# A change to a kernel

A Trainium2 kernel in Tile. Each change is traced through the code before it is run; then its result is given, and at the end why.

## The inputs

From the reference program:

~~~python
D_MODEL = 2048
BATCH = 1
SEQ = 512
DEPTH = 1
HEAD_DIM = 64
HEADS_PER_MIXER = 8
N_MIXERS = 4
MIX_WIDTH = N_MIXERS * HEADS_PER_MIXER * HEAD_DIM
D_FF = 4 * D_MODEL
QBLK = 128
EPS = 1e-6
NEG = -1e30
BIG = 1e30
N_BUCKETS = 32
MAX_EXACT = 16
MAX_DISTANCE = 4096
N_BIAS_HEADS = 3 * HEADS_PER_MIXER
NSA_KV_GROUPS = 2
NSA_Q_PER_GROUP = HEADS_PER_MIXER // NSA_KV_GROUPS
NSA_KV_WIDTH = NSA_KV_GROUPS * HEAD_DIM
NSA_CMP_LEN = 32
NSA_CMP_STRIDE = 16
NSA_CMP_HIDDEN = 256
NSA_SEL_LEN = 64
NSA_TOP_N = 16
NSA_WINDOW = 512
MOBA_BLOCK = 256
MOBA_TOPK = 3
LONGNET_PATTERNS = ((128, 1), (512, 4), (2048, 16))
GW = HEADS_PER_MIXER * HEAD_DIM
PROJ_SIZES = (
    GW, NSA_KV_WIDTH, NSA_KV_WIDTH, NSA_KV_WIDTH, NSA_KV_WIDTH, NSA_KV_WIDTH, NSA_KV_WIDTH, 3 * HEADS_PER_MIXER,
    GW, GW, GW,
    GW, GW, GW, HEADS_PER_MIXER,
    GW, GW, GW,
)
PROJ_WIDTH = 5920
kernel_name = "hybrid_nsa_moba_fox_longnet_block"
_drawn_inputs = setup_inputs
def setup_inputs(seed: int = 0) -> dict:
    key = jax.random.key(seed)
    ks = jax.random.split(key, 17)
    def nrm(k, shape, fan):
        return jax.random.normal(k, shape, jnp.float32) * fan ** -0.5
    def gain(k):
        return 1.0 + 0.05 * jax.random.normal(k, (DEPTH, D_MODEL), jnp.float32)
    cmp_in = NSA_CMP_LEN * HEAD_DIM
    return {
        "x": jax.random.normal(ks[0], (BATCH, SEQ, D_MODEL), jnp.float32),
        "w_in": nrm(ks[1], (DEPTH, D_MODEL, PROJ_WIDTH), D_MODEL),
        "w_out": nrm(ks[2], (DEPTH, MIX_WIDTH, D_MODEL), MIX_WIDTH),
        "g_mix_pre": gain(ks[3]),
        "g_mix_post": gain(ks[4]),
        "g_mlp_pre": gain(ks[5]),
        "g_mlp_post": gain(ks[6]),
        "w_up": nrm(ks[7], (DEPTH, D_MODEL, D_FF), D_MODEL),
        "w_down": nrm(ks[8], (DEPTH, D_FF, D_MODEL), D_FF),
        "cmp_pe": 0.1 * jax.random.normal(ks[9], (DEPTH, NSA_CMP_LEN, HEAD_DIM), jnp.float32),
        "phik_w1": nrm(ks[10], (DEPTH, cmp_in, NSA_CMP_HIDDEN), cmp_in),
        "phik_w2": nrm(ks[11], (DEPTH, NSA_CMP_HIDDEN, HEAD_DIM), NSA_CMP_HIDDEN),
        "phiv_w1": nrm(ks[12], (DEPTH, cmp_in, NSA_CMP_HIDDEN), cmp_in),
        "phiv_w2": nrm(ks[13], (DEPTH, NSA_CMP_HIDDEN, HEAD_DIM), NSA_CMP_HIDDEN),
        "fox_bias": 4.0 + 0.5 * jax.random.normal(ks[14], (DEPTH, HEADS_PER_MIXER), jnp.float32),
        "rel_bias": 0.5 * jax.random.normal(ks[15], (N_BUCKETS, N_BIAS_HEADS), jnp.float32),
    }
def setup_inputs(seed=0):
    import zlib
    import numpy as np
    out = dict(_drawn_inputs(seed))
    spreads = {}
    factors = {}
    for name, (base, spread) in spreads.items():
        noise = np.random.default_rng([zlib.crc32(name.encode()), seed]).standard_normal(out[name].shape)
        drawn = base * np.exp(spread * noise) if base else spread * noise
        out[name] = __import__('jax').numpy.asarray(drawn.astype(out[name].dtype))
    for name, factor in factors.items():
        out[name] = (out[name] * factor).astype(out[name].dtype)
    return out
~~~

## The kernel

This version passes the check below. Parts that the changes do not touch are left out, as marked.

~~~python
import math
from contextlib import ExitStack
import numpy as np
import concourse.bass as bass
import concourse.tile as tile
from concourse import mybir
from concourse._compat import with_exitstack
F32 = mybir.dt.float32
F32R = mybir.dt.float32r
AF = mybir.ActivationFunctionType
OP = mybir.AluOpType
T = 512
D = 2048
KT = D // 128
LAST = 11
NB = 32
NT = T // 128
DFF = 8192
PW = 5920
NC_CMP = 31
EPS = 1e-6
NEG = -1e30
QA, KCA, VCA, KSA, VSA, KWA, VWA, GA = 0, 512, 640, 768, 896, 1024, 1152, 1280
QB, KB, VB = 1304, 1816, 2328
QC, KC_, VC_, FC = 2840, 3352, 3864, 4376
QD, KD, VD = 4384, 4896, 5408
P_OFF = (0, 128, 384, 768)
def bcast_rows(ap, n, width):
    return bass.AP(tensor=ap.tensor, offset=ap.offset, ap=[[0, n], [1, width]])
@with_exitstack
def hybrid_block(ctx: ExitStack, tc: tile.TileContext, a, out):
    nc = tc.nc
    PSUM = bass.MemoryType.PSUM
    consts = ctx.enter_context(tc.tile_pool(name="consts", bufs=1, reuse_waits="tile"))
    big = ctx.enter_context(tc.tile_pool(name="big", bufs=1, reuse_waits="tile"))
    ps_ = tc.tile_pool(name="ps", bufs=1, reuse_waits="tile", space=PSUM)
    ps = ps_.__enter__()
    def bank(tag):
        return ps.tile([128, 512], F32, name=tag, tag=tag, bufs={"mm": 3, "sc": 2, "pt": 2, "ov": 1}[tag])
    spread = iter(("mm", "mm", "mm", "sc", "sc") * 100)
    def dram(name, shape):
        return nc.dram_tensor(name, shape, F32, kind="Internal").ap()
    bias_row = dram("bias_row", (24, 640))
    bias_rep = dram("bias_rep", (24, 32, 640))
    negc_d = dram("negc_d", (8, T))
    oTh_d = dram("oTh_d", (KT, 128, T))
    oTl_d = dram("oTl_d", (KT, 128, T))
    x1_d = dram("x1_d", (T, D))
    u_d = dram("u_d", (DFF // 256, 2, 128, 7 * 256))
    x2 = a["x"][0]
# ... lines 51 to 57 left out
    ident = consts.tile([128, 128], F32, name="ident")
# ... lines 59 to 65 left out
    def rstd_of(pool, ms):
        r = pool.tile([128, 1], F32, name="rs_r", tag="rs_r", bufs=2)
        nc.gpsimd.tensor_scalar(r, ms, EPS, None, op0=OP.add)
        nc.gpsimd.tensor_tensor(r, r, half, op=OP.pow)
        return r
    def split(h, l, src):
        nc.scalar.copy(h, src)
        nc.vector.tensor_tensor(l, src, h.bitcast(F32), op=OP.subtract)
    class Weights:
        def __init__(self, name, raw, hl):
            self.raw_pool = tc.tile_pool(name=name + "r", bufs=1, reuse_waits="tile", side="right")
            self.r = self.raw_pool.__enter__()
            self.pool = tc.tile_pool(name=name, bufs=1, reuse_waits="tile", side="right")
            self.p = self.pool.__enter__()
            self.raw, self.hl = raw, hl
            self.extra, self.turn = None, 0
# ... lines 82 to 88 left out
        def load_stat(self, w, col, width=128):
            t = self.r.tile([128, KT, 128], F32, name="raw", tag="raw", bufs=self.raw)
            nc.sync.dma_start(t[:, :, :width], w.rearrange("(k p) n -> p k n", p=128)[:, :, col:col + width])
            return t
        def load_mov(self, w, row, col):
            t = self.r.tile([128, 4, 512], F32, name="raw", tag="raw", bufs=self.raw)
            nc.sync.dma_start(t, w[row:row + 512].rearrange("(k p) n -> p k n", p=128)[:, :, col:col + 512])
            return t
        def pair(self, shape, dtype=F32R):
# ... lines 98 to 101 left out
            return tuple(p.tile(shape, dtype, name=tag, tag=tag, bufs=n) for tag in ("wh", "wl"))
        def split(self, t, shape):
            h, l = self.pair(shape)
            n = shape[1] // 4
            for c in range(4):
                cs = slice(n * c, n * (c + 1))
                split(h[:, cs], l[:, cs], t[:, cs])
            return h, l
        def stat(self, w, col):
            return self.split(self.load_stat(w, col), [128, KT, 128])
        def mov(self, w, row, col):
            return self.split(self.load_mov(w, row, col), [128, 4, 512])
    wa = Weights("wa", 2, 2)
    acth = big.tile([128, KT, T], F32R, name="acth")
    actl = big.tile([128, KT, T], F32R, name="actl")
    def tb(t):
        return slice(128 * t, 128 * (t + 1))
    def transpose_into(h, t, k0, tag="mm"):
        pt = bank(tag)
        for q in range(4):
            nc.tensor.transpose(pt[:, 128 * q:128 * (q + 1)], h[:, 128 * q:128 * (q + 1)], ident)
        split(acth[:, k0:k0 + 4, tb(t)], actl[:, k0:k0 + 4, tb(t)], pt.rearrange("p (k t) -> p k t", k=4))
    VW = 288
    vpool = tc.tile_pool(name="nsav", bufs=1, reuse_waits="tile", side="right")
    vA = vpool.__enter__().tile([128, NT, 4, 128], F32R, name="vA")
    with tc.tile_pool(name="start", bufs=1, reuse_waits="tile") as st:
        xs = []
        wvh = st.tile([128, KT, VW], F32R, name="wvh")
        wvl = st.tile([128, KT, VW], F32R, name="wvl")
        w_in_k = w_in.rearrange("(k p) n -> p k n", p=128)
        def load_x(t):
            xt = st.tile([128, D], F32, name="x", tag="x", bufs=3)
            nc.sync.dma_start(xt, x2[128 * t:128 * (t + 1)])
            xs.append(xt)
        def load_v(c):
            raw = wa.r.tile([128, 4, 512], F32, name="raw", tag="raw", bufs=wa.raw)
            ks_ = slice(4 * c, 4 * c + 4)
            o = 0
            for col, w in ((VSA, 128), (VWA, 128), (GA, 24), (FC, 8)):
                nc.sync.dma_start(raw[:, :, o:o + w], w_in_k[:, ks_, col:col + w])
                o += w
            split(wvh[:, ks_], wvl[:, ks_], raw[:, :, 0:VW])
        gB = st.tile([128, D], F32, name="gB")
        nc.scalar.dma_start(ident, a["c_ident"])
        load_x(0)
        nc.sync.dma_start(gB, bcast_rows(a["g_mix_pre"], 128, D))
        load_v(0)
        load_x(1)
        load_x(2)
        load_v(1)
        load_v(2)
        load_v(3)
        ss = st.tile([128, NT], F32, name="ss")
        junk = st.tile([128, D], mybir.dt.bfloat16, name="junk")
        def mean_square(t):
            nc.scalar.activation(junk, xs[t], AF.Square, scale=D ** -0.5, accum_out=ss[:, t:t + 1])
            return rstd_of(st, ss[:, t:t + 1])
        rs = [mean_square(0)]
        onehot = st.tile([32, 640], F32, name="onehot")
        cadd = st.tile([24, 640], F32, name="cadd")
        rel = st.tile([32, 24], F32, name="rel")
        foxb = st.tile([128, 8], F32, name="foxb")
        nc.scalar.dma_start(foxb, bcast_rows(a["fox_bias"], 128, 8))
        for t in range(NT):
            r = rs[t]
            if t + 1 < NT:
                if t == 0:
                    load_x(3)
                rs.append(mean_square(t + 1))
            for c in range(4):
                cs = slice(512 * c, 512 * (c + 1))
                nc.vector.scalar_tensor_tensor(xs[t][:, cs], xs[t][:, cs], r[:, 0:1], gB[:, cs],
                                               op0=OP.mult, op1=OP.mult)
                transpose_into(xs[t][:, cs], t, 4 * c)
            o = bank("pt")
            for k in range(KT):
                nc.tensor.matmul(o[:, 0:VW], acth[:, k, tb(t)], wvh[:, k], start=(k == 0), stop=False)
                nc.tensor.matmul(o[:, 0:VW], acth[:, k, tb(t)], wvl[:, k], start=False, stop=False)
                nc.tensor.matmul(o[:, 0:VW], actl[:, k, tb(t)], wvh[:, k], start=False, stop=(k == KT - 1))
            split(vA[:, t, :, 0:64], vA[:, t, :, 64:128], o[:, 0:256].rearrange("p (b d) -> p b d", b=4))
            nc.scalar.activation(gates[:, t], o[:, 256:280], AF.Exp, scale=-1.0)
            nc.vector.tensor_tensor(y[:, t], o[:, 280:288], foxb, op=OP.add)
        nc.sync.dma_start(rel, a["rel_bias"])
        nc.sync.dma_start(onehot, a["c_onehot"])
        nc.sync.dma_start(cadd, a["c_add"])
        nc.sync.dma_start(maskd, a["c_mask"])
        nc.sync.dma_start(valid, a["c_valid"])
        row = st.tile([24, 640], F32, name="row")
        for c in range(2):
            pb = bank("sc")
            nc.tensor.matmul(pb[0:24, 0:320], rel, onehot[:, 320 * c:320 * (c + 1)], start=True, stop=True)
            nc.vector.tensor_tensor(row[:, 320 * c:320 * (c + 1)], pb[0:24, 0:320],
                                    cadd[:, 320 * c:320 * (c + 1)], op=OP.add)
# ... lines 195 to 200 left out
    at = attn.__enter__()
# ... lines 202 to 204 left out
        return at.tile([128, NT], F32, name=tag, tag=tag, bufs=3)
    def forget_gates():
# ... lines 207 to 213 left out
        nc.vector.tensor_scalar(n_, y, -1.0, None, op0=OP.mult)
        nc.vector.tensor_tensor(ab, y, n_, op=OP.max)
        nc.scalar.activation(u, ab, AF.Exp, scale=-1.0)
        nc.vector.tensor_scalar(s, u, 2.0, None, op0=OP.add)
        nc.vector.reciprocal(s, s)
        nc.vector.tensor_tensor(s, s, u, op=OP.mult)
        nc.vector.tensor_tensor(s2, s, s, op=OP.mult)
        nc.vector.tensor_scalar(ac, s2, 1.0 / 17.0, None, op0=OP.mult)
        for k in range(7, 0, -1):
            nc.vector.scalar_tensor_tensor(ac, ac, 1.0 / (2 * k + 1), s2, op0=OP.add, op1=OP.mult)
        nc.vector.scalar_tensor_tensor(ac, ac, 1.0, s, op0=OP.add, op1=OP.mult)
        nc.vector.tensor_scalar(n_, n_, 0.0, None, op0=OP.max)
        nc.vector.scalar_tensor_tensor(lf, ac, -2.0, n_, op0=OP.mult, op1=OP.subtract)
        split(lh, ll, lf)
        for _ in range(16):
            yield
        pc = bank("sc")
# ... lines 231 to 235 left out
        nc.scalar.activation(ncT, pc[0:8, :], AF.Copy, scale=-1.0)
# ... lines 237 to 239 left out
        pq = bank("sc")
        for i in range(NT):
            nc.tensor.transpose(pq[:, 8 * i:8 * (i + 1)], ncT[:, tb(i)], ident[0:8, 0:8])
        nc.vector.tensor_scalar(cq, pq[:, 0:32].rearrange("p (t c) -> p t c", t=NT), -1.0, None, op0=OP.mult)
    class Projection:
        before = None
        def __init__(self, col, use, grain):
            self.col, self.use, self.grain = col, use, grain
        def load(self):
            self.raw = wa.load_stat(w_in, self.col)
        def pieces(self):
            self.h, self.l = wa.pair([128, KT, 128])
            for c in range(4):
                cs = slice(4 * c, 4 * c + 4)
                split(self.h[:, cs], self.l[:, cs], self.raw[:, cs])
                yield
        def products(self):
            o = bank("mm")
            n = 0
            for k in range(KT):
                for x, w in ((self.h, acth), (self.h, actl), (self.l, acth)):
                    nc.tensor.matmul(o, x[:, k], w[:, k], start=(n == 0), stop=(n == 3 * KT - 1))
# ... lines 262 to 264 left out
            background.append(self.use(o))
    class Compression:
        before = None
        def __init__(self, blk, w1, half, res, use):
            self.blk, self.w1, self.half, self.res, self.use = blk, w1, half, res, use
        def load(self):
            self.raw = wa.r.tile([128, 8, 256], F32, name="raw", tag="raw", bufs=wa.raw)
            rows = self.w1[0].rearrange("(k p) n -> p k n", p=128)
            nc.sync.dma_start(self.raw, rows[:, 8 * self.half:8 * self.half + 8])
        def pieces(self):
            self.h, self.l = wa.pair([128, 8, 256])
            for c in range(4):
                cs = slice(2 * c, 2 * c + 2)
                split(self.h[:, cs], self.l[:, cs], self.raw[:, cs])
                yield
        def products(self):
            if not self.half:
                self.res.append(bank("sc"))
            hid = self.res[0][0:62, 0:256]
            bh, bl = self.blk[self.half]
            for k in range(8):
                b = slice(62 * k, 62 * (k + 1))
                first, last = self.half == 0 and k == 0, self.half == 1 and k == 7
                nc.tensor.matmul(hid, bh[:, b], self.h[:, k], start=first, stop=False)
# ... lines 289 to 292 left out
            if self.half:
                hs = at.tile([128, T], F32, name="hs", tag="M", bufs=3)
                nc.vector.tensor_copy(hs[0:62, 0:256], hid)
                background.append(self.gelu(hs))
        def gelu(self, hs):
            for _ in range(5):
                yield
            hT_ = bank("sc")
            for hh in range(2):
                nc.tensor.transpose(hT_[:, 62 * hh:62 * (hh + 1)], hs[0:62, 128 * hh:128 * (hh + 1)],
                                    ident[0:62, 0:62])
# ... lines 304 to 306 left out
            nc.gpsimd.tensor_tensor(z_, x_, x_, op=OP.mult)
            nc.gpsimd.tensor_scalar(z_, z_, 0.044715, 1.0, op0=OP.mult, op1=OP.add)
            nc.gpsimd.tensor_tensor(z_, z_, x_, op=OP.mult)
            nc.scalar.activation(e_, z_, AF.Exp, scale=-2.0 * math.sqrt(2.0 / math.pi))
# ... lines 311 to 314 left out
            nc.gpsimd.tensor_tensor(g_[:, :, :, 0:NC_CMP], x_.rearrange("p (h g c) -> p h g c", h=2, g=2),
                                    e_.rearrange("p (h g c) -> p h g c", h=2, g=2), op=OP.mult)
# ... lines 317 to 319 left out
    def halves(h):
        return slice(64 * h, 64 * h + 64), slice(64 - 64 * h, 128 - 64 * h)
    def use_q(res):
        def use(o):
            for h in range(2):
                own, oth = halves(h)
                q = at.tile([128, T], F32R, name="q", tag="q", bufs=4)
                nc.scalar.activation(q[own], o[own], AF.Copy, scale=0.125)
                nc.vector.scalar_tensor_tensor(q[oth], o[own], 0.125, q[own].bitcast(F32),
                                               op0=OP.mult, op1=OP.subtract)
                res.append(q)
                yield
        return use
    def use_k(res, pool, tag, bufs, o=0):
        def use(x):
            for h in range(2):
# ... lines 336 to 342 left out
                res.append((kh, kl))
        return use
    class Values:
# ... lines 346 to 350 left out
        def get(self):
            if self.v is None:
                pt = bank("pt")
                for j in range(NT):
                    nc.tensor.transpose(pt[:, tb(j)], self.vt[:, tb(j)], ident)
                self.v = at.tile([128, NT, 2, 128], F32R, name="v", tag="v", bufs=2)
                split(self.v[:, :, :, 0:64], self.v[:, :, :, 64:128], pt.rearrange("p (j h d) -> p j h d", j=NT, h=2))
            return self.v
    class Toeplitz:
        def __init__(self, h):
            self.h, self.m = h, None
# ... lines 362 to 372 left out
    class Forget:
        def __init__(self, h):
            self.h, self.fb = h, None
        def fetch(self):
# ... lines 377 to 379 left out
            nc.sync.dma_start(nck, bcast_rows(negc_d[self.h:self.h + 1], 128, T))
            self.fb = fox.tile([128, 1280], F32, name="fb", tag="fb", bufs=2)
            for i in range(NT):
                n = 128 * i
                v = self.dense(i)
                nc.scalar.activation(v, nck[:, 0:n + 128], AF.Identity, bias=cq[:, i, self.h:self.h + 1], scale=1.0)
# ... lines 386 to 388 left out
    class Output:
        def __init__(self, kt):
            self.kt, self.oT = kt, None
        def add(self, ov, h):
# ... lines 393 to 397 left out
            if h:
# ... lines 399 to 405 left out
                else:
                    split(acth[:, self.kt], actl[:, self.kt], self.oT)
    class Head:
        def __init__(self, q, k, v, hv, bias, out, h, first=True, last=True, gate=None, blocks=None):
            self.q, self.k, self.v, self.hv, self.bias, self.gate, self.blocks = q, k, v, hv, bias, gate, blocks
            self.out, self.h, self.first, self.last = out, h, first, last
            self.done = False
        def fetch(self):
            self.bias.fetch()
        def exps(self, mx):
            nm, z = small("nm"), small("z")
            nc.vector.tensor_scalar(nm, mx, -1.0, None, op0=OP.mult)
            for i in range(NT):
                nc.scalar.activation(self.views[i], self.views[i], AF.Exp, bias=nm[:, i:i + 1], scale=1.0,
                                     accum_out=z[:, i:i + 1])
            return z
        def norm(self, z):
            rz = small("rz")
            nc.vector.reciprocal(rz, z)
            if self.gate is not None:
                nc.vector.tensor_tensor(rz, rz, self.gate, op=OP.mult)
            return rz
        def phase1(self):
# ... lines 429 to 433 left out
            for i in range(NT):
                n = 128 * (i + 1)
                sc = bank("sc")
                parts = [(0, i, slice(0, o + n))] if i < NT - 1 else [(0, i, slice(o, o + n))]
                d = o if i < NT - 1 else 0
                if o and i == 0:
                    parts.append((o + n, NT - 1, slice(0, o)))
                for at_, j, cols in parts:
                    w = cols.stop - cols.start
                    nc.tensor.matmul(sc[:, at_:at_ + w], self.q[:, tb(j)], kh[:, cols], start=True, stop=False)
                    nc.tensor.matmul(sc[:, at_:at_ + w], self.q[:, tb(j)], kl[:, cols], start=False, stop=True)
                nc.vector.tensor_tensor_reduce(out=self.views[i], in0=sc[:, d:d + n], in1=self.bias.dense(i),
                                               scale=1.0, scalar=-3e38, op0=OP.add, op1=OP.max,
                                               accum_out=mx[:, i:i + 1])
                if o and i < NT - 1:
                    self.blocks.take(i, sc[:, 0:o])
                if o and i == 0:
                    self.blocks.take(NT - 1, sc[:, o + n:o + n + o])
# ... lines 452 to 455 left out
            for i in range(NT):
                if i == 0:
                    nc.scalar.activation(self.views[i], self.views[i], AF.Copy, scale=rz[:, i:i + 1])
                    continue
                nc.vector.tensor_scalar(self.views[i], self.views[i], rz[:, i:i + 1], None, op0=OP.mult)
            yield
            yield
        def phase2(self):
            v = self.v()
            ovs = self.out.ov if not self.first else bank("ov")
            self.out.ov = ovs
            p = {}
            def turn(j):
                n = T - 128 * j
                pt = bank("pt")
                for i in range(j, NT):
                    nc.tensor.transpose(pt[:, tb(i - j)], self.P[:, P_OFF[i] + 128 * j:P_OFF[i] + 128 * (j + 1)],
                                        ident)
                ph = at.tile([128, T], F32R, name="ph", tag="ph", bufs=2)
                pl = at.tile([128, T], F32R, name="pl", tag="pl", bufs=2)
                split(ph[:, :n], pl[:, :n], pt[:, :n])
                p[j] = ph[:, :n], pl[:, :n]
            def product(j):
                ph, pl = p[j]
                o = ovs[:, 128 * j:]
                nc.tensor.matmul(o, v[:, j, self.hv], ph, start=(self.first and j == 0), stop=False)
# ... lines 482 to 498 left out
            self.done = True
            yield
    class Blocks(Head):
        def __init__(self, g, head, bias, out, h):
            super().__init__(None, None, None, g, bias, out, h, False, False, gates[:, :, head])
            self.head = head
# ... lines 505 to 522 left out
        def phase2(self):
            ov = self.out.ov
            pt = bank("pt")
# ... lines 526 to 537 left out
    end = object()
# ... lines 539 to 564 left out
        while not all(x.done for x in heads):
# ... lines 566 to 599 left out
    def use_blocks(res):
        def use(o):
# ... lines 602 to 612 left out
            for n in range(2):
                bh = at.tile([128, T], F32R, name="bkh", tag="bkh", bufs=4)
                bl = at.tile([128, T], F32R, name="bkl", tag="bkl", bufs=4)
                cs = slice(496 * n, 496 * (n + 1))
# ... lines 617 to 633 left out
    blk_k, blk_v, ks, kw = [], [], [], []
# ... lines 635 to 653 left out
    def nsa_units(p):
        qs = []
        use = use_q(qs)
        def done(o):
            yield from use(o)
            queue_nsa(p, qs)
        return [Projection(QA + 128 * p, done, GA_)]
    def plain_units(p, mixer, cols, bias, grain):
        qs, ks_, v = [], [], Values()
        def done(o):
            yield from v.use(o)
            out_ = Output(4 * mixer + p)
            heads = [Head(qs[h], ks_[h], v.get, h, bias(2 * p + h), out_, h) for h in range(2)]
            queue(heads)
            last_heads[:] = heads
# ... lines 669 to 688 left out
    def w3(o, xh, xl, wh, wl, first, last, chained=False):
        nc.tensor.matmul(o, xh, wh, start=first, stop=False, skip_group_check=chained)
        nc.tensor.matmul(o, xh, wl, start=False, stop=False, skip_group_check=chained)
        nc.tensor.matmul(o, xl, wh, start=False, stop=last, skip_group_check=chained)
# ... lines 693 to 702 left out
    class OutProjection:
        before = None
        def __init__(self, n):
            self.n = n
# ... lines 707 to 734 left out
    raws = [wa.load_mov(w_out, *blocks[n]) for n in range(2)]
    def next_out():
# ... lines 737 to 739 left out
        if n < len(blocks):
            raws.append(wa.load_mov(w_out, *blocks[n]))
# ... lines 742 to 745 left out
    g2 = pb.tile([128, D], F32, name="g2")
    mg = pb.tile([128, NT, D], F32, name="mg")
    ssm = pb.tile([128, NT, 4], F32, name="ssm")
    sq = pb.tile([128, 512], mybir.dt.bfloat16, name="sq")
    def mix_evac(o, t, cc, gp):
        cs = slice(512 * cc, 512 * (cc + 1))
        nc.scalar.activation(sq, o, AF.Square, scale=D ** -0.5, accum_out=ssm[:, t, cc:cc + 1])
        nc.vector.tensor_tensor(mg[:, t, cs], o, gp, op=OP.mult)
    r2s = []
    def second_norm(t):
        s1 = pb.tile([128, 2], F32, name="s1", tag="s1", bufs=2)
        nc.vector.tensor_reduce(s1[:, 0:1], ssm[:, t], axis=mybir.AxisListType.X, op=OP.add)
        r = rstd_of(pb, s1[:, 0:1])
        s2_ = pb.tile([128, 4], F32, name="s2_", tag="s2_", bufs=2)
        for cc in range(4):
            cs = slice(512 * cc, 512 * (cc + 1))
            xc = pb.tile([128, 512], F32, name="xc", tag="xc", bufs=4)
            nc.sync.dma_start(xc, x2[tb(t), cs])
            nc.vector.scalar_tensor_tensor(mg[:, t, cs], mg[:, t, cs], r[:, 0:1], xc, op0=OP.mult, op1=OP.add)
            nc.scalar.activation(sq, mg[:, t, cs], AF.Square, scale=D ** -0.5, accum_out=s2_[:, cc:cc + 1])
        nc.sync.dma_start(x1_d[tb(t)], mg[:, t])
        nc.vector.tensor_reduce(s1[:, 1:2], s2_, axis=mybir.AxisListType.X, op=OP.add)
        r2s.append(rstd_of(pb, s1[:, 1:2]))
    def turn_norm(t):
        r2 = r2s[t]
        for cc in range(4):
            cs = slice(512 * cc, 512 * (cc + 1))
            hc = pb.tile([128, 512], F32, name="hc", tag="hc", bufs=4)
            nc.vector.scalar_tensor_tensor(hc, mg[:, t, cs], r2[:, 0:1], g2[:, cs], op0=OP.mult, op1=OP.mult)
            transpose_into(hc, t, 4 * cc, ("pt", "mm" if t == NT - 1 else "pt")[cc % 2])
    for cc in range(4):
        cs = slice(512 * cc, 512 * (cc + 1))
        gp = pb.tile([128, 512], F32, name="gp", tag="gp", bufs=2)
        nc.sync.dma_start(gp, bcast_rows(a["g_mix_post"][:, cs], 128, 512))
        if cc == 2:
            nc.sync.dma_start(g2, bcast_rows(a["g_mlp_pre"], 128, D))
        os_ = first_out if cc == 0 else [bank(next(spread)) for _ in range(NT)]
        serial = []
        for ku in range(4 if cc else 0):
            wh, wl = next_out()
            if cc == 3 and ku:
                serial.append((wh, wl))
                continue
            for kk_ in range(4):
                k = 4 * ku + kk_
                for t in range(NT):
                    w3(os_[t], acth[:, k, tb(t)], actl[:, k, tb(t)], wh[:, kk_], wl[:, kk_], k == 0, k == KT - 1)
        for t in range(NT):
            for k in range(4, 4 + 4 * len(serial)):
                wh, wl = serial[k // 4 - 1]
                w3(os_[t], acth[:, k, tb(t)], actl[:, k, tb(t)], wh[:, k % 4], wl[:, k % 4], False, k == KT - 1)
# ... lines 797 to 801 left out
    def up(o, w, cols):
        for k in range(KT):
            w3(o[:, cols], w[0][:, k], w[1][:, k], acth[:, k, cols], actl[:, k, cols], k == 0, k == KT - 1)
    HF = DFF // 2
    HT = T // 2
    NJ = HF // 128
    PLAIN = 2
# ... lines 809 to 815 left out
    def up(o, w, cols):
        for k in range(KT):
            w3(o[:, cols], w[0][:, k], w[1][:, k], acth[:, k, cols], actl[:, k, cols], k == 0, k == KT - 1)
    firsts = [wa.load_stat(w_up, 0), wa.load_stat(w_up, HF)]
    w_first = [wa.split(firsts[0], [128, KT, 128]), wa.split(firsts[1], [128, KT, 128])]
    o_first = [bank("ov"), bank("mm")]
    up(o_first[0], w_first[0], slice(0, HT))
    turn_norm(2)
    up(o_first[1], w_first[1], slice(0, HT))
# ... lines 825 to 830 left out
    sxh, sxl = ([(s4p if n == 3 else sxp).tile([128, KT // 2, HT], F32R, name=f"{tag}{n}") for n in range(4)]
                for tag in ("sxh", "sxl"))
    w_first.append(wa.stat(w_up, 128))
# ... lines 834 to 837 left out
    def left_sums(kk, tmp):
        kk = slice(2 * kk, 2 * kk + 2)
# ... lines 840 to 849 left out
        split(sxh[0][:, kk], sxl[0][:, kk], a22)
# ... lines 851 to 853 left out
        split(sxh[1][:, kk], sxl[1][:, kk], a11)
        split(sxh[2][:, kk], sxl[2][:, kk], a21)
        sums(a12, a12, a11, OP.add)
        split(sxh[3][:, kk], sxl[3][:, kk], a12)
    up(o_first[0], w_first[0], slice(HT, T))
    w_first.append(wa.stat(w_up, HF + 128))
    up(o_first[1], w_first[1], slice(HT, T))
    class Right:
        def __init__(self, parts, order):
            self.new_parts, self.order = parts, order
            self.t, self.parts, self.added = {}, {}, set()
# ... lines 865 to 871 left out
        def divide(self, g):
            if g < len(self.order):
                n, p = self.order[g]
                h, l = self.parts[g] = self.new_parts(g)
                split(h, l, self.t[n, BLOCK[p]])
# ... lines 877 to 879 left out
    slots = [wa.r.tile([128, D], F32, name="raw", tag="raw", bufs=wa.raw) for _ in range(2)]
    def slot(n):
        slots.append(slots.pop(0))
        return slots[-1].rearrange("p (k n) -> p k n", n=n)
    def load_up(n):
        if n < NP:
            for j in (2, 1):
                t = slot(128)
                col = HF * (j - 1) + 128 * (n + PLAIN)
                nc.sync.dma_start(t, w_up.rearrange("(k p) n -> p k n", p=128)[:, :, col:col + 128])
# ... lines 890 to 898 left out
    for n in range(2):
        o_first.append(bank("mm"))
        up(o_first[2 + n], w_first[2 + n], slice(0, T))
    wa.close()
    more_ = tc.tile_pool(name="more", bufs=1, reuse_waits="tile", side="right")
    more = more_.__enter__()
    slots[:0] = [more.tile([128, D], F32, name=f"place{n}") for n in range(3)]
# ... lines 906 to 911 left out
    def activate(j, v):
        nc.scalar.activation(v, v, AF.Relu)
        uc = fp.tile([128, 8, HT], F32, name="uc", tag="uc")
        nc.scalar.activation(uc[:, 0:4], v, AF.Square)
# ... lines 916 to 921 left out
        uh = fp.tile([128, 7, HT], F32R, name="uh")
        split(uh, uc[:, 1:8].bitcast(F32R), uc[:, 1:8])
        yield
        nc.sync.dma_start(u_d[j, 0], uh.bitcast(F32))
# ... lines 926 to 963 left out
    def load_down(n, *names):
        if n < 2 * NCH:
            c, np_ = divmod(n, 2)
            for name in names:
                i, j = int(name[1]) - 1, int(name[2]) - 1
                row, col = HF * i + 512 * c, D // 2 * j + 512 * np_
                t = rdown.t[n, name] = slot(512)
                nc.sync.dma_start(t, w_down[row:row + 512].rearrange("(k p) n -> p k n", p=128)[:, :, col:col + 512])
    for n in range(NP):
# ... lines 973 to 976 left out
        for p in range(7):
# ... lines 978 to 985 left out
            first = c not in acc
            if first:
                acc[c] = pu.tile([128, 512], F32, name=c, tag=c, bufs=2)
            o = acc[c][:, 0:HT]
            wh, wl = rup.parts.pop(g)
            for k in range(8):
                ah, al = left(LEFT[p], k)
                w3(o, wh[:, k], wl[:, k], ah, al, first and k == 0, k == 7, True)
# ... lines 994 to 1023 left out
            else:
                nc.vector.tensor_tensor(v[:, 0], o, cp[:, 2], op=OP.add)
                running.append(activate(n + PLAIN, v))
            advance()
    pu_.__exit__(None, None, None)
    pd_ = tc.tile_pool(name="pd", bufs=1, reuse_waits="tile", space=PSUM)
    pd = pd_.__enter__()
# ... lines 1031 to 1040 left out
    def load_x1(t, place):
        x1s[t] = place.rearrange("p k n -> p (k n)")
        nc.sync.dma_start(x1s[t], x1_d[tb(t)])
    def squares(t, j, np_):
        nc.scalar.activation(sq2, zblock(t, j)[:, np_], AF.Square, scale=D ** -0.5,
                             accum_out=ssy[:, t, 2 * j + np_:2 * j + np_ + 1])
    def scaled(t, j, np_, eng):
        ya = zblock(t, j)[:, np_]
        eng.tensor_tensor(ya, ya, g3[j][:, 512 * np_:512 * (np_ + 1)], op=OP.mult)
    def done(ts, j, np_):
        for t in ts:
            squares(t, j, np_)
            scaled(t, j, np_, nc.gpsimd)
    def rstd_last(t):
        s1 = dp.tile([128, 1], F32, name="sy", tag="sy", bufs=2)
        nc.vector.tensor_reduce(s1, ssy[:, t], axis=mybir.AxisListType.X, op=OP.add)
        return rstd_of(dp, s1)
    def final(t, r):
        for j in ((0, 1) if t < 2 else (1, 0)):
            for m in (range(2) if (t, j) == (NT - 1, 0) else (slice(0, 2),)):
                xs_ = x1s[t][:, D // 2 * j:D // 2 * (j + 1)].rearrange("p (a b) -> p a b", a=2)[:, m]
                nc.vector.scalar_tensor_tensor(xs_, zblock(t, j)[:, m], r[:, 0:1], xs_, op0=OP.mult, op1=OP.add)
                queue_ = nc.scalar if t == NT - 1 and (j or m == 0) else nc.sync
                queue_.dma_start(out[0, tb(t), D // 2 * j:D // 2 * (j + 1)].rearrange("p (a b) -> p a b", a=2)[:, m],
                                 xs_)
    def zop(name, np_, o, op):
        nc.vector.tensor_tensor(z[name][:, np_], z[name][:, np_], o, op=op)
    JOIN = (("n", "7", OP.subtract), ("f", "u", OP.subtract), ("n", "u", OP.subtract), ("e", "u", OP.add))
    joined = set()
    for g, (n, p) in enumerate(rdown.order):
        c, np_ = divmod(n, 2)
        last = n >= END
        pos = g - 7 * END if last else g % 7
        ch = {(END, X): "c", (END + 1, M7): "f", (END + 1, X): "a"}.get((n, p), CHAIN[p])
        first = p in (M1, N5, M2, M7) or last and p == X
        if first:
            acc[ch] = pd.tile([128, 2, 512], F32, name=ch, tag=ch)
        o = acc[ch]
        wh, wl = rdown.parts.pop(g)
        uh, ul = u_part(LEFT[p], 0), u_part(LEFT[p], 1)
        end = n == END + 1 and p == X
        for k, t in ([(k, t) for t in range(2) for k in range(4)] if end else
                     [(k, t) for k in range(4) for t in range(2)]):
            w3(o[:, t], uh[:, k, tb(t)], ul[:, k, tb(t)], wh[:, k], wl[:, k], first and k == 0, k == 3, True)
        if n == 0 and p < 3:
            advance()
            if p == 2:
                assert not running
                fp_.__exit__(None, None, None)
                s4_.__exit__(None, None, None)
                zl_ = tc.tile_pool(name="zl", bufs=1, reuse_waits="tile")
                zl = zl_.__enter__()
                dp_ = tc.tile_pool(name="down", bufs=1, reuse_waits="tile", side="right")
                dp = dp_.__enter__()
                for m, name in enumerate(("11", "n", "u", "f", "7", "e")):
# ... lines 1096 to 1098 left out
                g3 = [dp.tile([128, D // 2], F32, name=f"g3{m}") for m in range(2)]
                slots.insert(1, dp.tile([128, D], F32, name="place"))
# ... lines 1101 to 1119 left out
        elif pos in (8, 10):
            for t, name in enumerate(("b22", "b21") if pos == 8 else ("b12", "b11")):
                load_x1(t if pos == 8 else t + 2, rdown.t[END + 1 if pos == 8 else END, name])
        if n == 3 and p < 2:
            nc.sync.dma_start(g3[p], bcast_rows(a["g_mlp_post"][:, 1024 * p:1024 * (p + 1)], 128, 1024))
# ... lines 1125 to 1134 left out
        elif p == M2:
            zacc("11", np_, o, 1)
            if last:
                done((0, 1), 0, np_)
# ... lines 1139 to 1141 left out
                zop("n", np_, o, OP.subtract)
                zop("e", np_, o, OP.add)
            else:
                zacc("u", np_, o, c)
        elif p == M7:
            if np_ in joined:
                zop("n", np_, o, OP.subtract)
            else:
                zacc("7", np_, o, c)
            if last:
                zop("e", np_, o, OP.add)
                done((2, 3), 1, np_)
        elif p == M3:
            zacc("f", np_, o, c)
            if last:
                done((0, 1), 1, np_)
            if last and np_:
                for t in range(2):
                    final(t, rstd_last(t))
        elif not end:
            zacc("e", np_, o, c)
            if last:
                done((2, 3), 0, np_)
        else:
            for t in (2, 3):
                nc.vector.tensor_tensor(z["e"][:, 1, t % 2], o[:, t % 2], z["e"][:, 1, t % 2], op=OP.add)
                squares(t, 0, 1)
                r = rstd_last(t)
                scaled(t, 0, 1, nc.vector)
                final(t, r)
    pd_.__exit__(None, None, None)
    dp_.__exit__(None, None, None)
    more_.__exit__(None, None, None)
    wa.raw_pool.__exit__(None, None, None)
    zl_.__exit__(None, None, None)
    sx_.__exit__(None, None, None)
_INS = ["x", "w_in", "w_out", "g_mix_pre", "g_mix_post", "g_mlp_pre", "g_mlp_post", "w_up", "w_down",
        "cmp_pe", "phik_w1", "phik_w2", "phiv_w1", "phiv_w2", "fox_bias", "rel_bias"]
def shape_constants():
    delta = 511 - np.arange(640)
    edges = np.array([16, 23, 32, 46, 64, 91, 128, 182, 256, 363])
    bucket = np.where(delta < 16, np.maximum(delta, 0), 15 + np.searchsorted(edges, delta, side="right"))
    onehot = ((bucket[None, :] == np.arange(32)[:, None]) & (delta >= 0)[None, :]).astype(np.float32)
    causal = np.where(delta >= 0, 0.0, NEG)
    mult = (delta <= 128).astype(int) + (delta % 4 == 0) + (delta % 16 == 0)
    dil = np.where((delta >= 0) & (mult > 0), np.log(np.maximum(mult, 1)), NEG)
    add = np.concatenate([np.tile(causal, (16, 1)), np.tile(dil, (8, 1))]).astype(np.float32)
    p = np.arange(128)
    return {
        "c_ident": np.eye(128, dtype=np.float32),
        "c_onehot": onehot,
        "c_add": add,
        "c_mask": np.where(p[None, :] <= p[:, None], 0.0, NEG).astype(np.float32),
        "c_valid": (p[:, None] >= 31).astype(np.float32),
        "c_ut": (np.arange(T)[None, :] >= p[:, None]).astype(np.float32),
    }
def kernel(**inputs):
    import concourse.bacc as _bacc
    from concourse.bass_utils import run_bass_kernel_spmd as _run
    nc = _bacc.Bacc("TRN2", target_bir_lowering=False, num_devices=1, dynamic_dma_scratch_size=4096)
    arrays, aps = {}, {}
    named = {name: np.ascontiguousarray(inputs[name]) for name in _INS}
    named.update(shape_constants())
    for name, arr in named.items():
        arrays[f"in_{name}_dram"] = arr
        aps[name] = nc.dram_tensor(f"in_{name}_dram", arr.shape, mybir.dt.from_np(arr.dtype),
                                   kind="ExternalInput").ap()
    out = nc.dram_tensor("out_0_dram", (1, T, D), F32, kind="ExternalOutput").ap()
    with tile.TileContext(nc) as tc:
        hybrid_block(tc, aps, out)
    r = _run(nc, [arrays], core_ids=[0])
    return r.results[0]["out_0_dram"]
~~~

## The check

Each version is built for the chip and then run in the instruction-level simulator with its race detector on. The run must end, and the outputs must be finite and agree with the reference within bounds. A version can fail by a data race, a semaphore race, a deadlock, NaN or inf, wrong values, a read of memory that it has not written, or a refusal by the build. The simulator fills memory that was never written with NaN and refuses most reads of bytes that still belong to an earlier tile. Tile gives a tile its slot at its first write; tiles of one tag take their slots in the order in which the code first writes them, while other ready work may be reordered; a deadlock over slots is found when the kernel is built. The race detector takes semaphore waits and drains, with what follows from them, as order. Queue order serves between TensorE's matmuls and transposes, except in the row-tile case below; on another engine it does not order a compute instruction's write after an earlier compute instruction's read, whatever the distance. It also counts as data races, when nothing orders them, two engines on one PSUM bank and 32-partition quadrant, reads included; two matmuls from different row tiles of one tiling mode into one bank and quadrant; and two Pool instructions in which different Q7 cores both read or both write the same 16 partitions, the cores being counted from each operand's start partition. A wait on an engine's compute instruction covers its earlier compute instructions. Most reads of SBUF or PSUM bytes last written under another tensor's name are refused, padding included.

## Change 1, to the kernel above

~~~diff
--- before.py
+++ after.py
@@ -27,9 +27,27 @@
 P_OFF = (0, 128, 384, 768)
 def bcast_rows(ap, n, width):
     return bass.AP(tensor=ap.tensor, offset=ap.offset, ap=[[0, n], [1, width]])
+class InOrder:
+    class Engine:
+        def __init__(self, owner, name):
+            self.owner, self.name = owner, name
+        def __getattr__(self, op):
+            f = getattr(getattr(self.owner.tc.nc, self.name), op)
+            def call(*args, **kw):
+                ins = f(*args, **kw)
+                if self.name in self.owner.kept:
+                    self.owner.tc.keep_in_program_order(ins)
+                return ins
+            return call
+    def __init__(self, tc):
+        self.tc, self.kept = tc, set()
+        self.tensor, self.vector, self.scalar, self.gpsimd, self.sync = (
+            InOrder.Engine(self, name) for name in ("tensor", "vector", "scalar", "gpsimd", "sync"))
+    def __getattr__(self, name):
+        return getattr(self.tc.nc, name)
 @with_exitstack
 def hybrid_block(ctx: ExitStack, tc: tile.TileContext, a, out):
-    nc = tc.nc
+    nc = InOrder(tc)
     PSUM = bass.MemoryType.PSUM
     consts = ctx.enter_context(tc.tile_pool(name="consts", bufs=1, reuse_waits="tile"))
     big = ctx.enter_context(tc.tile_pool(name="big", bufs=1, reuse_waits="tile"))
@@ -131,56 +149,107 @@
         w_in_k = w_in.rearrange("(k p) n -> p k n", p=128)
         def load_x(t):
             xt = st.tile([128, D], F32, name="x", tag="x", bufs=3)
-            nc.sync.dma_start(xt, x2[128 * t:128 * (t + 1)])
+            for c in range(1 if t else 2):
+                cs = slice(0, D) if t else slice(D // 2 * c, D // 2 * (c + 1))
+                nc.sync.dma_start(xt[:, cs], x2[128 * t:128 * (t + 1), cs])
             xs.append(xt)
-        def load_v(c):
-            raw = wa.r.tile([128, 4, 512], F32, name="raw", tag="raw", bufs=wa.raw)
-            ks_ = slice(4 * c, 4 * c + 4)
-            o = 0
-            for col, w in ((VSA, 128), (VWA, 128), (GA, 24), (FC, 8)):
-                nc.sync.dma_start(raw[:, :, o:o + w], w_in_k[:, ks_, col:col + w])
-                o += w
-            split(wvh[:, ks_], wvl[:, ks_], raw[:, :, 0:VW])
         gB = st.tile([128, D], F32, name="gB")
-        nc.scalar.dma_start(ident, a["c_ident"])
-        load_x(0)
-        nc.sync.dma_start(gB, bcast_rows(a["g_mix_pre"], 128, D))
-        load_v(0)
-        load_x(1)
-        load_x(2)
-        load_v(1)
-        load_v(2)
-        load_v(3)
+        g4 = st.tile([4, 512], F32, name="g4")
+        sel = st.tile([4, 512], F32, name="sel")
+        sel_r, gh, gl = (st.tile([4, 512], F32R, name=name) for name in ("sel_r", "gh", "gl"))
         ss = st.tile([128, NT], F32, name="ss")
+        ss2 = st.tile([128, 2], F32, name="ss2")
         junk = st.tile([128, D], mybir.dt.bfloat16, name="junk")
-        def mean_square(t):
-            nc.scalar.activation(junk, xs[t], AF.Square, scale=D ** -0.5, accum_out=ss[:, t:t + 1])
-            return rstd_of(st, ss[:, t:t + 1])
-        rs = [mean_square(0)]
         onehot = st.tile([32, 640], F32, name="onehot")
         cadd = st.tile([24, 640], F32, name="cadd")
         rel = st.tile([32, 24], F32, name="rel")
         foxb = st.tile([128, 8], F32, name="foxb")
+        nc.kept.update(("tensor", "vector", "scalar", "gpsimd", "sync"))
+        nc.scalar.dma_start(sel, a["c_sel"])
+        nc.scalar.dma_start(g4, a["g_mix_pre"].rearrange("o (c n) -> (o c) n", c=4))
+        nc.scalar.dma_start(ident, a["c_ident"])
         nc.scalar.dma_start(foxb, bcast_rows(a["fox_bias"], 128, 8))
-        for t in range(NT):
-            r = rs[t]
-            if t + 1 < NT:
-                if t == 0:
-                    load_x(3)
-                rs.append(mean_square(t + 1))
+        raws = {}
+        def load_v(c):
+            raws[c] = wa.r.tile([128, 4, 512], F32, name="raw", tag="raw", bufs=wa.raw)
+            o = 0
+            for col, w in ((VSA, 128), (VWA, 152), (FC, 8)):
+                nc.sync.dma_start(raws[c][:, :, o:o + w], w_in_k[:, 4 * c:4 * c + 4, col:col + w])
+                o += w
+        def split_v(c):
+            split(wvh[:, 4 * c:4 * c + 4], wvl[:, 4 * c:4 * c + 4], raws[c][:, :, 0:VW])
+        def mean_square(t):
+            nc.scalar.activation(junk, xs[t], AF.Square, scale=D ** -0.5, accum_out=ss[:, t:t + 1])
+            return rstd_of(st, ss[:, t:t + 1])
+        def scale_x(t, r, c):
+            cs = slice(512 * c, 512 * (c + 1))
+            nc.vector.scalar_tensor_tensor(xs[t][:, cs], xs[t][:, cs], r[:, 0:1], gB[:, cs],
+                                           op0=OP.mult, op1=OP.mult)
+        def transposed(t, r, between=lambda c: None):
+            scale_x(t, r, 0)
             for c in range(4):
-                cs = slice(512 * c, 512 * (c + 1))
-                nc.vector.scalar_tensor_tensor(xs[t][:, cs], xs[t][:, cs], r[:, 0:1], gB[:, cs],
-                                               op0=OP.mult, op1=OP.mult)
-                transpose_into(xs[t][:, cs], t, 4 * c)
-            o = bank("pt")
-            for k in range(KT):
+                if c < 3:
+                    between(c)
+                    scale_x(t, r, c + 1)
+                transpose_into(xs[t][:, 512 * c:512 * (c + 1)], t, 4 * c)
+        values = {}
+        def value_products(t, chunks):
+            if t not in values:
+                values[t] = bank("pt")
+            o = values[t]
+            for k in range(4 * chunks[0], 4 * chunks[-1] + 4):
                 nc.tensor.matmul(o[:, 0:VW], acth[:, k, tb(t)], wvh[:, k], start=(k == 0), stop=False)
                 nc.tensor.matmul(o[:, 0:VW], acth[:, k, tb(t)], wvl[:, k], start=False, stop=False)
                 nc.tensor.matmul(o[:, 0:VW], actl[:, k, tb(t)], wvh[:, k], start=False, stop=(k == KT - 1))
+        def value_uses(t):
+            o = values[t]
             split(vA[:, t, :, 0:64], vA[:, t, :, 64:128], o[:, 0:256].rearrange("p (b d) -> p b d", b=4))
             nc.scalar.activation(gates[:, t], o[:, 256:280], AF.Exp, scale=-1.0)
             nc.vector.tensor_tensor(y[:, t], o[:, 280:288], foxb, op=OP.add)
+        load_x(0)
+        load_v(0)
+        load_v(1)
+        load_x(1)
+        nc.vector.tensor_copy(sel_r, sel)
+        split(gh, gl, g4)
+        spreads = [bank(tag) for tag in ("sc", "sc", "pt", "pt")]
+        for c, gb in enumerate(spreads):
+            nc.tensor.matmul(gb, sel_r[:, tb(c)], gh, start=True, stop=False)
+            nc.tensor.matmul(gb, sel_r[:, tb(c)], gl, start=False, stop=True)
+        def spread_g(c):
+            nc.vector.tensor_copy(gB[:, 512 * c:512 * (c + 1)], spreads[c])
+        for c in range(2):
+            cs = slice(D // 2 * c, D // 2 * (c + 1))
+            nc.scalar.activation(junk[:, cs], xs[0][:, cs], AF.Square, scale=D ** -0.5, accum_out=ss2[:, c:c + 1])
+        nc.gpsimd.tensor_tensor(ss[:, 0:1], ss2[:, 0:1], ss2[:, 1:2], op=OP.add)
+        r = rstd_of(st, ss[:, 0:1])
+        spread_g(0)
+        spread_g(1)
+        transposed(0, r, lambda c: spread_g(c + 2) if c < 2 else None)
+        split_v(0)
+        load_v(2)
+        value_products(0, (0,))
+        split_v(1)
+        load_v(3)
+        load_x(2)
+        r = mean_square(1)
+        value_products(0, (1,))
+        transposed(1, r, lambda c: split_v(2) if c == 1 else None)
+        load_x(3)
+        split_v(3)
+        value_products(0, (2, 3))
+        r = mean_square(2)
+        value_uses(0)
+        transposed(2, r)
+        value_products(1, (0, 1, 2, 3))
+        r = mean_square(3)
+        value_uses(1)
+        transposed(3, r)
+        value_products(2, (0, 1, 2, 3))
+        value_uses(2)
+        value_products(3, (0, 1, 2, 3))
+        value_uses(3)
+        nc.kept.clear()
         nc.sync.dma_start(rel, a["rel_bias"])
         nc.sync.dma_start(onehot, a["c_onehot"])
         nc.sync.dma_start(cadd, a["c_add"])
@@ -1055,8 +1124,8 @@
         s1 = dp.tile([128, 1], F32, name="sy", tag="sy", bufs=2)
         nc.vector.tensor_reduce(s1, ssy[:, t], axis=mybir.AxisListType.X, op=OP.add)
         return rstd_of(dp, s1)
-    def final(t, r):
-        for j in ((0, 1) if t < 2 else (1, 0)):
+    def final(t, r, columns):
+        for j in columns:
             for m in (range(2) if (t, j) == (NT - 1, 0) else (slice(0, 2),)):
                 xs_ = x1s[t][:, D // 2 * j:D // 2 * (j + 1)].rearrange("p (a b) -> p a b", a=2)[:, m]
                 nc.vector.scalar_tensor_tensor(xs_, zblock(t, j)[:, m], r[:, 0:1], xs_, op0=OP.mult, op1=OP.add)
@@ -1079,9 +1148,13 @@
         wh, wl = rdown.parts.pop(g)
         uh, ul = u_part(LEFT[p], 0), u_part(LEFT[p], 1)
         end = n == END + 1 and p == X
+        halves_ = [o[:, t] for t in range(2)]
+        if end:
+            halves_[1] = pd.tile([128, 2, 512], F32, name="e", tag="e")[:, 1]
+            nc.kept.update(("tensor", "vector", "scalar", "gpsimd"))
         for k, t in ([(k, t) for t in range(2) for k in range(4)] if end else
                      [(k, t) for k in range(4) for t in range(2)]):
-            w3(o[:, t], uh[:, k, tb(t)], ul[:, k, tb(t)], wh[:, k], wl[:, k], first and k == 0, k == 3, True)
+            w3(halves_[t], uh[:, k, tb(t)], ul[:, k, tb(t)], wh[:, k], wl[:, k], first and k == 0, k == 3, True)
         if n == 0 and p < 3:
             advance()
             if p == 2:
@@ -1150,25 +1223,37 @@
                 zacc("7", np_, o, c)
             if last:
                 zop("e", np_, o, OP.add)
-                done((2, 3), 1, np_)
+                if np_:
+                    squares(2, 1, np_)
+                    squares(3, 1, np_)
+                    scaled(3, 1, np_, nc.gpsimd)
+                else:
+                    done((2, 3), 1, np_)
         elif p == M3:
             zacc("f", np_, o, c)
             if last:
                 done((0, 1), 1, np_)
             if last and np_:
                 for t in range(2):
-                    final(t, rstd_last(t))
+                    final(t, rstd_last(t), (0, 1))
         elif not end:
             zacc("e", np_, o, c)
             if last:
                 done((2, 3), 0, np_)
         else:
-            for t in (2, 3):
-                nc.vector.tensor_tensor(z["e"][:, 1, t % 2], o[:, t % 2], z["e"][:, 1, t % 2], op=OP.add)
+            def last_sum(t):
+                nc.vector.tensor_tensor(z["e"][:, 1, t % 2], halves_[t % 2], z["e"][:, 1, t % 2], op=OP.add)
                 squares(t, 0, 1)
-                r = rstd_last(t)
-                scaled(t, 0, 1, nc.vector)
-                final(t, r)
+            last_sum(2)
+            scaled(2, 1, 1, nc.vector)
+            r = rstd_last(2)
+            scaled(2, 0, 1, nc.vector)
+            last_sum(3)
+            final(2, r, (1,))
+            r3 = rstd_last(3)
+            scaled(3, 0, 1, nc.vector)
+            final(2, r, (0,))
+            final(3, r3, (1, 0))
     pd_.__exit__(None, None, None)
     dp_.__exit__(None, None, None)
     more_.__exit__(None, None, None)
@@ -1189,6 +1274,7 @@
     p = np.arange(128)
     return {
         "c_ident": np.eye(128, dtype=np.float32),
+        "c_sel": np.repeat(np.eye(4, dtype=np.float32), 128, axis=1),
         "c_onehot": onehot,
         "c_add": add,
         "c_mask": np.where(p[None, :] <= p[:, None], 0.0, NEG).astype(np.float32),
~~~

### Trace

1. Hunks, in order.
 - `InOrder` wraps `tc.nc` and calls `tc.keep_in_program_order(ins)` for engines named in `kept`.
 - Start section: `load_x(0)` is cut in two and `load_v` is cut to three DMAs. `gB` is made by matmuls from `g4`, `sel`, `sel_r`, `gh`, `gl` through two "sc" and two "pt" banks. `ss2` is new, and values, transposes and splits are reordered.
 - `final` takes `columns`.
 - The end product puts half 1 in a new `pd` tile "e", and four engines are kept.
 - M7, np_ = 1: block (2,1) is scaled later, on Vector.
 - The last block is reordered.
 - `c_sel` is added.

2. Wrapper. Does anything lose its target? `nc.tensor`, `nc.vector` and the others are instance attributes, and `nc.dram_tensor` falls to `getattr(self.tc.nc, name)`. `scaled(..., nc.vector)` and `queue_.dma_start` both work through `Engine.__getattr__`. The body of `keep_in_program_order` is not printed; its name says the kept instructions of an engine stay in code order. That makes slot cycles the main question.

3. Constant. `np.repeat(np.eye(4), 128, axis=1)` is [4,512], with row c equal to one in columns 128c to 128c+127. It enters `named` through `shape_constants()`, so `a["c_sel"]` exists. For c = 2, `sel_r[:, 256:384].T @ gh` gives 128 rows, each `gh[2]`. `g4` is (1,2048) rearranged to [4,512], so row 2 is g[1024:1536], matching `gB[:, 1024:1536]`. Operands are SBUF F32R on partitions 0 to 3, and N = 512 fills one bank. Start and stop are set properly per bank. `gh + gl` keeps the residual, and the ones are exact.

4. Who writes before the first read? `sel` and `g4` are DMAed on the Scalar queue, then `tensor_copy(sel_r, sel)` and `split(gh, gl, g4)`. Each `gB` chunk: 0 and 1 precede `transposed(0)`. `between(0)` is `spread_g(2)`, before `scale_x(1)`; `between(1)` is `spread_g(3)`, before `scale_x(2)`; `scale_x(3)` comes at c = 2. Every chunk is ready.

5. `load_v` columns: VSA 128, then VWA = 1152 with width 152. It reaches 1304, and GA = 1280 begins 128 columns in, so gates land at raw 256:280. FC lands at 280:288. The total is 288 = VW, and `value_uses` reads those same columns.

6. SBUF slots under program order. "raw" has 2: v0 and v1 take them. `load_v(2)` follows `split_v(0)`, and `load_v(3)` follows `split_v(1)`. "x" has 3: x0, x1, x2. `load_x(3)` needs x0 free, whose last reader is in `transposed(0)`, earlier in the code. The sync order is x0, x0, v0, v1, x1, v2, v3, x2, x3. v2 waits for `split_v(0)`, which depends only on v0 and on earlier Vector and Scalar work using x0. No wait points forward. "rs_r" has 2: the third (t = 2) needs r0, used last in `transposed(0)`; the fourth needs r1, used last in `transposed(1)`, which precedes it.

7. PSUM slots. "sc": spreads 0 and 1. "pt": spreads 2 and 3, then values[0] needs spread 2 (read at `between(0)`), and values[1] needs spread 3. values[2] needs `value_uses(0)`, before `transposed(2)`. values[3] needs `value_uses(1)`, before `transposed(3)`. The fourth "mm" transpose needs the first one's split, already issued in code. No cycle appears.

8. Accumulation for t = 0 runs k 0..3, 4..7, 8..15, with start only at k = 0 and stop at k = 15. Transposes between them go to "mm" banks. The Trainium skill's PSUM page limits a `first_mm` clear to its own bank, so values[0] keeps its partial sum. wvh chunk 1 is split before `(1,)`. Chunks 2 and 3 are split before `(2, 3)`, since `split_v(2)` runs at c == 1 of `transposed(1)` and `split_v(3)` runs right after. The full products for t = 1, 2, 3 come later.

9. Mean square for t = 0: two halves each write a column of `ss2`, then Pool adds them into `ss[:, 0:1]` and `rstd_of` reads that. The scale D^-0.5 is unchanged in each half, so the sum is the full mean. All Pool operands start at partition 0, and Tile supplies the waits.

10. Space. New `st` tiles are five of 2048 B plus `ss2`, about 10.3 KB. Visible sum: acth/actl 65536, wa 16384 + 32768, vA 8192, wvh/wvl 36864, x 24576, gB 8192, junk 4096, onehot/cadd/row 7680, then about 10.5 KB with the small tiles. That is about 215 KB plus consts. Active size is 229376, less the 4096 scratch requested, giving 225280. The consts ident, maskd, gates and y are about 1.5 KB. Lines 59 to 65 are left out, but small tiles leave several KB.

11. End product. `first` is true for (END+1, X), so both halves open with start at k = 0. Half 0 is `o[:, 0]` of "a"; half 1 is [:, 1] of the new "e" tile. Readers use `halves_[t % 2]`, and the unwritten `o[:, 1]` and `e[:, 0]` are never read. Is there room? Two banks per tag and eight banks allow four tags. "a", "c" and "f" are printed, but whether `CHAIN` holds "e" is in left-out lines. Four products open chains in the ordinary round, and `pu` uses bufs=2 of one bank for such tags, which suits exactly four letters. If "e" is the fourth, its last reader precedes the end product in code, so the slot frees.

12. Block (2,1) at M7, np_ = 1: both squares are issued, t = 3 is scaled on Pool, and t = 2 is left. `scaled(2, 1, 1, nc.vector)` precedes `final(2, r, (1,))`. It is scaled once, and after its square. np_ = 0 still goes through `done`. The printed lines between M7 and end touch only "e" or blocks 0 and 1.

13. Tail order. `rstd_last(2)` follows `squares(2,0,1)`, the last missing column of ssy. `scaled(2,0,1)` follows that square. `rstd_last(3)` follows `last_sum(3)`. r and r3 are live together in two "rs_r" slots, and the t = 0, 1 ones were spent at M3. `final` covers t = 2 columns 1 and 0, and t = 3 columns (1, 0), with m = 0 and m = 1 both written. All output rows are stored once. Kept Vector work waits only on earlier matmuls, squares and Pool steps, so no cycle forms here either.

14. Weighing. No printed line gives a race, a wrong index or a slot cycle. The residual risks are the "e" tag's bank count (H) and the start section's space (H), then an unseen interaction of program order with slots (D). The riskiest new access is the half-1 product in the "e" tile; `halves_[t % 2]` in `last_sum` closes its reads. The forecast is a pass.

Verdict before the run: it passes the check (chance of passing: 82 in 100).

### Result

The version passed the check. It also gave the right result on a Trainium2 chip.

## Why change 1 passed

A near version deadlocked:

~~~text
DeadlockException: Deadlock detected!
Tile x_144 (needed by I-145, InstDMACopy from kernel.py::134) is waiting for a slot of tag 'x' (without tag= or offset=, a tile's tag is its name) of pool 'start' (bufs=3); all of that tag's slots are held by x_108, x_110, x_98.
If the tiles on a line above must be live at the same time, raise bufs= for their tag or give some of them another tag.
  line 1210, in kernel: with tile.TileContext(nc, linearize=True) as tc:
~~~

From that version to this one (the hunks that bear on the fault; 6 others are left out):

~~~diff
--- before.py
+++ after.py
@@ -28,7 +28,25 @@
 def bcast_rows(ap, n, width):
     return bass.AP(tensor=ap.tensor, offset=ap.offset, ap=[[0, n], [1, width]])
+class InOrder:
+    class Engine:
+        def __init__(self, owner, name):
+            self.owner, self.name = owner, name
+        def __getattr__(self, op):
+            f = getattr(getattr(self.owner.tc.nc, self.name), op)
+            def call(*args, **kw):
+                ins = f(*args, **kw)
+                if self.name in self.owner.kept:
+                    self.owner.tc.keep_in_program_order(ins)
+                return ins
+            return call
+    def __init__(self, tc):
+        self.tc, self.kept = tc, set()
+        self.tensor, self.vector, self.scalar, self.gpsimd, self.sync = (
+            InOrder.Engine(self, name) for name in ("tensor", "vector", "scalar", "gpsimd", "sync"))
+    def __getattr__(self, name):
+        return getattr(self.tc.nc, name)
 @with_exitstack
 def hybrid_block(ctx: ExitStack, tc: tile.TileContext, a, out):
-    nc = tc.nc
+    nc = InOrder(tc)
     PSUM = bass.MemoryType.PSUM
     consts = ctx.enter_context(tc.tile_pool(name="consts", bufs=1, reuse_waits="tile"))
@@ -132,54 +150,105 @@
         def load_x(t):
             xt = st.tile([128, D], F32, name="x", tag="x", bufs=3)
-            nc.sync.dma_start(xt, x2[128 * t:128 * (t + 1)])
+            for c in range(1 if t else 2):
+                cs = slice(0, D) if t else slice(D // 2 * c, D // 2 * (c + 1))
+                nc.sync.dma_start(xt[:, cs], x2[128 * t:128 * (t + 1), cs])
             xs.append(xt)
-        def load_v(c):
-            raw = wa.r.tile([128, 4, 512], F32, name="raw", tag="raw", bufs=wa.raw)
-            ks_ = slice(4 * c, 4 * c + 4)
-            o = 0
-            for col, w in ((VSA, 128), (VWA, 128), (GA, 24), (FC, 8)):
-                nc.sync.dma_start(raw[:, :, o:o + w], w_in_k[:, ks_, col:col + w])
-                o += w
-            split(wvh[:, ks_], wvl[:, ks_], raw[:, :, 0:VW])
         gB = st.tile([128, D], F32, name="gB")
-        nc.scalar.dma_start(ident, a["c_ident"])
-        load_x(0)
-        nc.sync.dma_start(gB, bcast_rows(a["g_mix_pre"], 128, D))
-        load_v(0)
-        load_x(1)
-        load_x(2)
-        load_v(1)
-        load_v(2)
-        load_v(3)
+        g4 = st.tile([4, 512], F32, name="g4")
+        sel = st.tile([4, 512], F32, name="sel")
+        sel_r, gh, gl = (st.tile([4, 512], F32R, name=name) for name in ("sel_r", "gh", "gl"))
         ss = st.tile([128, NT], F32, name="ss")
+        ss2 = st.tile([128, 2], F32, name="ss2")
         junk = st.tile([128, D], mybir.dt.bfloat16, name="junk")
-        def mean_square(t):
-            nc.scalar.activation(junk, xs[t], AF.Square, scale=D ** -0.5, accum_out=ss[:, t:t + 1])
-            return rstd_of(st, ss[:, t:t + 1])
-        rs = [mean_square(0)]
         onehot = st.tile([32, 640], F32, name="onehot")
         cadd = st.tile([24, 640], F32, name="cadd")
         rel = st.tile([32, 24], F32, name="rel")
         foxb = st.tile([128, 8], F32, name="foxb")
+        nc.kept.update(("tensor", "vector", "scalar", "gpsimd", "sync"))
+        nc.scalar.dma_start(sel, a["c_sel"])
+        nc.scalar.dma_start(g4, a["g_mix_pre"].rearrange("o (c n) -> (o c) n", c=4))
+        nc.scalar.dma_start(ident, a["c_ident"])
         nc.scalar.dma_start(foxb, bcast_rows(a["fox_bias"], 128, 8))
-        for t in range(NT):
-            r = rs[t]
-            if t + 1 < NT:
-                if t == 0:
-                    load_x(3)
-                rs.append(mean_square(t + 1))
+        raws = {}
+        def load_v(c):
+            raws[c] = wa.r.tile([128, 4, 512], F32, name="raw", tag="raw", bufs=wa.raw)
+            o = 0
+            for col, w in ((VSA, 128), (VWA, 152), (FC, 8)):
+                nc.sync.dma_start(raws[c][:, :, o:o + w], w_in_k[:, 4 * c:4 * c + 4, col:col + w])
+                o += w
+        def split_v(c):
+            split(wvh[:, 4 * c:4 * c + 4], wvl[:, 4 * c:4 * c + 4], raws[c][:, :, 0:VW])
+        def mean_square(t):
+            nc.scalar.activation(junk, xs[t], AF.Square, scale=D ** -0.5, accum_out=ss[:, t:t + 1])
+            return rstd_of(st, ss[:, t:t + 1])
+        def scale_x(t, r, c):
+            cs = slice(512 * c, 512 * (c + 1))
+            nc.vector.scalar_tensor_tensor(xs[t][:, cs], xs[t][:, cs], r[:, 0:1], gB[:, cs],
+                                           op0=OP.mult, op1=OP.mult)
+        def transposed(t, r, between=lambda c: None):
+            scale_x(t, r, 0)
             for c in range(4):
-                cs = slice(512 * c, 512 * (c + 1))
-                nc.vector.scalar_tensor_tensor(xs[t][:, cs], xs[t][:, cs], r[:, 0:1], gB[:, cs],
-                                               op0=OP.mult, op1=OP.mult)
-                transpose_into(xs[t][:, cs], t, 4 * c)
-            o = bank("pt")
-            for k in range(KT):
+                if c < 3:
+                    between(c)
+                    scale_x(t, r, c + 1)
+                transpose_into(xs[t][:, 512 * c:512 * (c + 1)], t, 4 * c)
+        values = {}
+        def value_products(t, chunks):
+            if t not in values:
+                values[t] = bank("pt")
+            o = values[t]
+            for k in range(4 * chunks[0], 4 * chunks[-1] + 4):
                 nc.tensor.matmul(o[:, 0:VW], acth[:, k, tb(t)], wvh[:, k], start=(k == 0), stop=False)
                 nc.tensor.matmul(o[:, 0:VW], acth[:, k, tb(t)], wvl[:, k], start=False, stop=False)
                 nc.tensor.matmul(o[:, 0:VW], actl[:, k, tb(t)], wvh[:, k], start=False, stop=(k == KT - 1))
+        def value_uses(t):
+            o = values[t]
             split(vA[:, t, :, 0:64], vA[:, t, :, 64:128], o[:, 0:256].rearrange("p (b d) -> p b d", b=4))
             nc.scalar.activation(gates[:, t], o[:, 256:280], AF.Exp, scale=-1.0)
             nc.vector.tensor_tensor(y[:, t], o[:, 280:288], foxb, op=OP.add)
+        load_x(0)
+        load_v(0)
+        load_v(1)
+        load_x(1)
+        nc.vector.tensor_copy(sel_r, sel)
+        split(gh, gl, g4)
+        spreads = [bank(tag) for tag in ("sc", "sc", "pt", "pt")]
+        for c, gb in enumerate(spreads):
+            nc.tensor.matmul(gb, sel_r[:, tb(c)], gh, start=True, stop=False)
+            nc.tensor.matmul(gb, sel_r[:, tb(c)], gl, start=False, stop=True)
+        def spread_g(c):
+            nc.vector.tensor_copy(gB[:, 512 * c:512 * (c + 1)], spreads[c])
+        for c in range(2):
+            cs = slice(D // 2 * c, D // 2 * (c + 1))
+            nc.scalar.activation(junk[:, cs], xs[0][:, cs], AF.Square, scale=D ** -0.5, accum_out=ss2[:, c:c + 1])
+        nc.gpsimd.tensor_tensor(ss[:, 0:1], ss2[:, 0:1], ss2[:, 1:2], op=OP.add)
+        r = rstd_of(st, ss[:, 0:1])
+        spread_g(0)
+        spread_g(1)
+        transposed(0, r, lambda c: spread_g(c + 2) if c < 2 else None)
+        split_v(0)
+        load_v(2)
+        value_products(0, (0,))
+        split_v(1)
+        load_v(3)
+        load_x(2)
+        r = mean_square(1)
+        value_products(0, (1,))
+        transposed(1, r, lambda c: split_v(2) if c == 1 else None)
+        load_x(3)
+        split_v(3)
+        value_products(0, (2, 3))
+        r = mean_square(2)
+        value_uses(0)
+        transposed(2, r)
+        value_products(1, (0, 1, 2, 3))
+        r = mean_square(3)
+        value_uses(1)
+        transposed(3, r)
+        value_products(2, (0, 1, 2, 3))
+        value_uses(2)
+        value_products(3, (0, 1, 2, 3))
+        value_uses(3)
+        nc.kept.clear()
         nc.sync.dma_start(rel, a["rel_bias"])
         nc.sync.dma_start(onehot, a["c_onehot"])
@@ -1208,5 +1294,5 @@
                                    kind="ExternalInput").ap()
     out = nc.dram_tensor("out_0_dram", (1, T, D), F32, kind="ExternalOutput").ap()
-    with tile.TileContext(nc, linearize=True) as tc:
+    with tile.TileContext(nc) as tc:
         hybrid_block(tc, aps, out)
     r = _run(nc, [arrays], core_ids=[0])
~~~

The easiest place to break is tag "x" in pool 'start', which has `bufs=3` for four row blocks. The near version kept `if t == 0: load_x(3)` ahead of the first `scalar_tensor_tensor` and transpose of `xs[0]`, and it built with `linearize=True`. The message says the DMA of x_144 waits while x_108, x_110 and x_98 hold all three slots. The code makes only four tiles of that tag and first writes them in code order, so the holders are blocks 1, 2 and 0, and block 3 waits. Forced into one program order, that load must precede the very reads that would free block 0's slot.

In this version `load_x(3)` comes after `transposed(0, r, ...)` and `transposed(1, r, ...)`, so all readers of `xs[0]` stand earlier in code. `load_v(2)` likewise follows `split_v(0)`, and `load_v(3)` follows `split_v(1)`. In "pt", `values[0]` and `values[1]` reuse banks whose `spread_g(2)` and `spread_g(3)` reads come earlier.

The rule is that a load forced into one program order across all engines must not precede the last use of the tile whose slot it needs. It follows from the message and the stated slot rules. The old kernel passed with the early load because other ready work could be reordered around it. This version drops `linearize=True` and keeps order through `kept`. Whether the old load position fails under `kept` alone is not run.

The trace in hindsight. The forecast was right. Step 6 decided it, by finding x0's last reader ahead of `load_x(3)`; step 7 did the same for PSUM.
Step 6, "depends only on v0 and on earlier Vector and Scalar work": `split_v(0)` also follows TensorE transposes and Pool's `rstd_of`, all earlier in code.
Step 13, "waits only on earlier matmuls, squares and Pool steps": `final` also reads `x1s`, loaded by DMA from `x1_d`.
Step 2 guessed at `keep_in_program_order`, step 10's total rested on left-out tiles, and step 11's "e" slot on the left-out `CHAIN`. The pass settles that the build found space, banks and no slot cycle.

To carry over. When a change forces one program order across all engines on a Tile kernel, check for each tag that every load needing a reused slot stands after the last reader of the tile it replaces.
